# A change to a kernel

A Trainium2 kernel in raw Bass. Each change is traced through the code before it is run; then its result is given, and at the end why.

## The inputs

From the reference program:

~~~python
D_MODEL = 1024
BATCH = 1
SEQ = 256
DEPTH = 1
EPS = 1e-5
HYENA_WIDTH = D_MODEL // 2
SHORT_CONV = 3
FILTER_EMB_DIM = 17
FILTER_BANDS = (FILTER_EMB_DIM - 1) // 2
FILTER_HIDDEN = 64
DECAY_TARGET = 1e-2
FAST_DECAY_PCT = 0.3
SLOW_DECAY_PCT = 1.5
ATTN_HEADS = 4
ATTN_HEAD_DIM = 64
ATTN_V_DIM = 2 * ATTN_HEAD_DIM
ATTN_WIDTH = ATTN_HEADS * ATTN_V_DIM
Q_BLOCK = 128
N_BRANCHES = 2
IN_COLS = 3 * HYENA_WIDTH + 3 * ATTN_WIDTH + N_BRANCHES * D_MODEL
N_EXPERTS = 32
TOP_K = 4
D_EXPERT = D_MODEL
SWIGLU_LIMIT = 7.0
SWIGLU_ALPHA = 1.702
EXPERT_BLOCK = 256
kernel_name = "hybrid_hyena_diffattn_moe_adaln"
~~~

The reference program's inputs, by name, type and shape:

~~~text
x: float32 [1, 256, 1024]
c: float32 [1, 1024]
w_ada: float32 [1, 1024, 6144]
b_ada: float32 [1, 6144]
norm_mix_g: float32 [1, 1024]
w_in: float32 [1, 1024, 5120]
b_in: float32 [1, 5120]
hy_conv_w: float32 [1, 3, 1536]
hy_conv_b: float32 [1, 1536]
filt_w1: float32 [1, 17, 64]
filt_b1: float32 [1, 64]
filt_w2: float32 [1, 64, 64]
filt_b2: float32 [1, 64]
filt_w3: float32 [1, 64, 64]
filt_b3: float32 [1, 64]
filt_w4: float32 [1, 64, 1024]
filt_freq: float32 [1, 64]
hy_d_skip: float32 [1, 512]
lambda_qk: float32 [1, 4, 64]
attn_subln_g: float32 [1, 128]
w_hy_out: float32 [1, 512, 1024]
w_attn_out: float32 [1, 512, 1024]
w_mix_out: float32 [1, 1024, 1024]
norm_ffn_g: float32 [1, 1024]
w_router: float32 [1, 1024, 32]
b_router: float32 [1, 32]
w_gate_up: float32 [1, 32, 1024, 2048]
b_gate_up: float32 [1, 32, 2048]
w_down: float32 [1, 32, 1024, 1024]
b_down: float32 [1, 32, 1024]
final_norm_g: float32 [1024]
~~~

## The kernel

This version passes the check below. Parts that the changes do not touch are left out, as marked.

~~~python
import math
from contextlib import ExitStack
import concourse.bass as bass
# ... lines 4 to 9 stand in the diff
P = 128
D = 1024
L = 256
TT = L // P
KD = D // P
# ... lines 15 to 17 left out
E = 32
TOPK = 4
# ... lines 20 to 23 left out
EPS = 1e-5
LAM_INIT = 0.2
SLOPES = [2.0 ** (-8.0 * (h + 1) / HEADS) for h in range(HEADS)]
# ... lines 27 to 33 stand in the diff
TABW = _at
def host_tables():
    import numpy as np
    t = np.arange(L)
    f = np.arange(L)
    ang = 2.0 * np.pi * np.outer(t, f) / (2 * L)
    dft = np.concatenate([np.cos(ang), np.sin(ang)], axis=1)
    dft[:, L] = np.cos(np.pi * t)
    wt = np.full(2 * L, 2.0)
    wt[0] = wt[L] = 1.0
    inv = (dft * wt[None, :] / (2 * L)).T
    tl = np.linspace(0.0, 1.0, L, dtype=np.float32)[:, None]
    w = (np.float32(2.0 * math.pi) * np.arange(L, dtype=np.float32)[:, None] / np.float32(L)).astype(np.float32)
    fr = np.linspace(1e-4, 7, 8, dtype=np.float32)[None, :]
    z = np.concatenate([tl, np.cos(fr * w), -np.sin(fr * w)], axis=1)
    deltas = np.linspace(math.log(1e-2) / 1.5, math.log(1e-2) / 0.3, HW, dtype=np.float32)
    decay = np.exp(-tl * np.abs(deltas))
    back = decay.copy()
    back[0] = 0.0
    tab = np.zeros((P, TABW), np.float32)
    put = lambda n, v: tab.__setitem__((slice(None), slice(TAB[n][0], TAB[n][0] + TAB[n][1])), v)
    r = np.arange(P)
    put("ident", np.eye(P))
    put("tri", (r[:, None] < r[None, :]).astype(np.float32))
    put("iota", r[None, :])
# ... lines 59 to 65 stand in the diff
    dist = np.abs(np.arange(L)[:, None] - np.arange(L)[None, :]).reshape(TT, P, L)
    put("dist", dist.transpose(1, 0, 2).reshape(P, TT * L))
    c = lambda a: np.ascontiguousarray(a, np.float32)
    return {"t_small": tab, "t_dft": c(dft), "t_inv": c(inv), "t_z": c(z.T),
            "t_decay": c(np.stack([decay, back]))}
def build(nc, a, out):
    with ExitStack() as ctx:
# ... lines 73 to 77 left out
        for name, words in (
                ("ring", 24576), ("dft", 1024), ("inv", 1024), ("qm", 2048), ("ur", 12 * 258), ("uc", 3072),
                ("kf", 2560), ("x", 2048), ("adr", 1536), ("on", 512), ("xn", 2048), ("ht", 2048),
                ("kt", 1024), ("ve", 1024), ("sc", 1024), ("at", 512), ("ab", 512),
                ("g1b", 1024), ("g2b", 1024), ("gub", 1024),
                ("tab", TABW), ("prm", 128), ("prmT", 128), ("lam", 256), ("bv", 512), ("br", 32),
                ("cs", 256), ("modc", 48), ("tiny", 890)):
# ... lines 85 to 87 left out
        ps = ctx.enter_context(nc.psum_tensor("ps", [P, 8, 512], F32))
        def at(name, off=0, words=None):
            o, w = regions[name]
            words = w - off if words is None else words
            assert off + words <= w, name
            return arena[:, o + off:o + off + words]
        def tab(name):
            o, w = TAB[name]
            return at("tab", o, w)
# ... lines 97 to 99 left out
        ident, tri, iota, ones, lane = tab("ident"), tab("tri"), tab("iota"), tab("ones"), tab("lane32")
# ... lines 101 to 105 left out
        xn = at("xn").rearrange("p (t d) -> p t d", t=TT)
        gate_hy = at("xn").rearrange("p (c t) -> p c t", c=KD)
        hT = at("ht").rearrange("p (k t) -> p k t", k=KD)
# ... lines 109 to 111 left out
        merged = at("ur", 0, 2048).rearrange("p (c t) -> p c t", c=KD)
# ... lines 113 to 115 left out
        gate_at = [ucv[:, 8 + i, :] if i < 4 else at("ur", 2048 + 256 * (i - 4), 256) for i in range(KD)]
# ... lines 117 to 127 left out
        kT = at("kt").rearrange("p (h t) -> p h t", h=HEADS)
        ve = at("ve").rearrange("p (t e) -> p t e", t=TT)
        sc = [at("sc", 512 * j, 512).rearrange("p (c k) -> p c k", c=2) for j in range(2)]
        flat = [at("sc", 512 * j, 512) for j in range(2)]
        ab = [at("ab", 256 * j, 256) for j in range(2)]
        aT = [at("at", 256 * j, 256).rearrange("p (k q) -> p k q", k=TT) for j in range(2)]
        on = at("on")
        adr = [at("adr", 512 * g, 512) for g in range(3)]
        gain = at("at")
        prm, prmT = at("prm"), at("prmT")
        cs = at("cs").rearrange("p (k r) -> p k r", k=KD)
        wr = at("lam").rearrange("p (k e) -> p k e", k=KD)
# ... lines 140 to 146 stand in the diff
            o = tiny_at[0]
            tiny_at[0] += words
            return at("tiny", o, words)
        ss, rs, ss4 = tiny(2), tiny(2), tiny(4)
        lamcol, lam2, negm, sums, rinv, rlam = tiny(1), tiny(2), tiny(4), tiny(4), tiny(4), tiny(2)
        oss, ors, nwt = tiny(4), tiny(4), tiny(8)
# ... lines 153 to 160 stand in the diff
        pk = tiny(8).rearrange("p (k t) -> p k t", k=TOPK)
        M = tiny(64).rearrange("p (t e) -> p t e", t=TT)
        G = tiny(64).rearrange("p (t e) -> p t e", t=TT)
        nov, exc, inc, tmpe = tiny(32), tiny(48), tiny(32), tiny(32)
        cntT = at("sc", 384, 128)
        ef = tiny(ITEMS)
        ohI = tiny(ITEMS + 2)
        pairs_f = tiny(3)
        cmpI = at("kt", 0, 512).rearrange("p (i e) -> p i e", i=EXTRA)
        pos_k = at("sc", 0, 256).rearrange("p (k t e) -> p k t e", k=TOPK, t=TT)
        part = at("sc", 512, 256)
        wrk2 = at("sc", 768, 64).rearrange("p (t e) -> p t e", t=TT)
        rank = at("sc", 832, 64).rearrange("p (t e) -> p t e", t=TT)
        cntT2 = at("sc", 256, 128)
        GT = at("at", 0, 256)
        hTp = at("ht", 0, 1024).rearrange("p (k s) -> p k s", k=KD)
# ... lines 177 to 182 left out
        u_sb, s_sb, t_sb, g_sb = at("kt", 0, 512), at("kt", 512, 512), at("ve", 0, 512), at("ve", 512, 512)
        mask = at("cs", 0, 128).rearrange("p (i s) -> p i s", i=2)
        fin = at("xn").rearrange("p (t d) -> p t d", t=TT)
# ... lines 186 to 188 left out
        ang, turns = at("kt", 0, 256), at("kt", 256, 256)
        C_C, C_BHY, C_BQ, C_BK, C_BG, C_W, C_CB, C_DS, C_SG, C_F = 0, 8, 20, 24, 28, 44, 80, 92, 96, 97
# ... lines 191 to 194 left out
        names = """tab_in x_in prm_in filt_in decay_in dft_in inv_in ada_in lam_in bv_in br_in wr_in gain_in
            gub_in bd_in fg_in out_done res_ps bd_sb
            prm_zero qm_zero pad_zero prmT_ps prmT_sb sig_c silu_c
            f1_ps f2_ps f3_ps f4_ps ang_1 ang_2 ang_3 hid_1 hid_2 hid_3 filt_sb
            weighted x_sq xn_rdy xT_ps ada_used ada0_sb ada1_sb ada2_sb mc_ps
# ... lines 200 to 207 stand in the diff
        S = {n: sem(n) for n in names}
        s_front = [sem(f"front_in{j}") for j in range(6)]
        s_slot = [sem(f"slot_in{k}") for k in range(10)]
        s_last = [sem(f"last_down_in{c}") for c in range(4)]
        pj_bank = (0, 1, 4, 5)
        class Steps:
            def __init__(self, eng, s, base=0):
                self.eng, self.s, self.base, self.n = eng, s, base, 0
            def __call__(self, ins):
                ins.then_inc(self.s, 1)
                self.n += 1
                self.eng.wait_ge(self.s, self.base + self.n)
            def start(self, ins):
                ins.then_inc(self.s, 1)
                self.n += 1
        def sig(eng, ins, name, value):
            ins.then_inc(S[name], 1)
            eng.wait_ge(S[name], value)
# ... lines 226 to 233 left out
        blocks += [("in", j, 0) for j in range(6, 10)] + [("hy", 0, 0), ("att", 0, 0), ("mix", 0, 0), ("mix", 1, 0)]
# ... lines 235 to 269 left out
        fgB = slots[fixed_slot[A0]][:, 0:D]
# ... lines 271 to 273 left out
        def _(sp):
            def wait_used(b):
                kind, i, j = b
                if kind == "ada":
                    sp.wait_ge(S["ada_used"], 4 * i + j + 1)
# ... lines 279 to 285 stand in the diff
            sp.wait_ge(S["prm_zero"], 1)
            rows = lambda v: v.rearrange("(r n) -> r n", n=P)
            pieces = [(C_C, 8, rows(a["c"][0])), (C_BHY, 20, rows(a["b_in"][0, 0:2560])),
# ... lines 289 to 291 left out
            for r0, n, src in pieces:
                sp.dma_start(prm[r0:r0 + n, :], src).then_inc(S["prm_in"], 16)
            for r, name in ((C_F, "filt_b1"), (C_F + 1, "filt_b2"), (C_F + 2, "filt_b3"), (C_F + 3, "filt_freq")):
                sp.dma_start(prm[r:r + 1, 0:64], a[name]).then_inc(S["prm_in"], 16)
            for n, b in enumerate(blocks):
                if n >= 6:
                    wait_used(blocks[n - 6])
                sp.dma_start(block_view(b), block_source(b)).then_inc(s_front[n % 6], 16)
                if n == 0:
                    sp.dma_start(decay, a["t_decay"].rearrange("s (t p) c -> p s t c", p=P)).then_inc(S["decay_in"], 16)
                elif n == 2:
                    sp.dma_start(dft, a["t_dft"].rearrange("(t p) f -> p t f", p=P)).then_inc(S["dft_in"], 16)
            def gate_up(place_, expert, j):
# ... lines 305 to 307 left out
                sp.dma_start(dst, src).then_inc(landed, 16)
            def down(place_, expert, c):
# ... lines 310 to 312 left out
                sp.dma_start(dst, src).then_inc(landed, 16)
            wait_used(blocks[-6])
            gate_up(place(0, 0), 0, 0)
            sp.wait_ge(S["s_ps"], 2 * HEADS)
# ... lines 317 to 322 left out
            sp.wait_ge(S["pj_sb"], KD)
            down(place(0, DA + 1), 0, 1)
            sp.dma_start(b_down[0:E, :], a["b_down"][0]).then_inc(S["bd_in"], 16)
            wait_used(blocks[-2])
# ... lines 327 to 337 stand in the diff
            def pair_of(p, e_a, e_b):
                for j in range(NJ):
                    free(p, A0 + j)
                    gate_up(place(p, A0 + j), e_a, j)
                for c in range(NC):
                    if isinstance(p, int):
                        free(p, DA + c)
                    else:
                        sp.wait_ge(S["consumed"], used(p, c - 1))
# ... lines 347 to 354 left out
                else:
                    for c in range(4):
                        sp.wait_ge(S["consumed"], used(p, DA + c // 2 + 1))
                        sp.dma_start(piece(c), w_dn[bass.ds(e_b, 1), c // 2, :, 2048 * (c % 2):2048 * (c % 2 + 1)]
                                     .rearrange("o p n -> p (o n)")).then_inc(s_last[c], 16)
            def expert_of(index):
                return sp.value_load(table_i[0:1, bass.ds(index, 1)], min_val=0, max_val=E - 1)
# ... lines 362 to 366 left out
            sp.wait_ge(S["tables"], 2)
            n_pairs = sp.value_load(table_i[0:1, 48:49], min_val=E // 2, max_val=ITEMS // 2)
            with sp.Fori(FIXED, n_pairs) as p:
                pair_of(p, expert_of(p * 2), expert_of(p * 2 + 1))
            q = sp.value_load(table_i[0:1, 49:50], min_val=E // 2 - 1, max_val=ITEMS // 2 - 1)
            sp.wait_ge(S["consumed"], used(q, DA))
            sp.dma_start(fgB, a["final_norm_g"][:].partition_broadcast(P)).then_inc(S["fg_in"], 16)
            for t in range(TT):
                for h in range(2):
                    sp.wait_ge(S["fin_rdy"], 2 * t + h + 1)
                    sp.dma_start(out[0, t * P:(t + 1) * P, 512 * h:512 * (h + 1)], fin[:, t, 512 * h:512 * (h + 1)])\
                        .then_inc(S["out_done"], 16)
            sp.wait_ge(S["out_done"], 16 * TT * 2)
        @block.gpsimd
        def _(pool):
            nc.gpsimd.memset(prm, 0.0).then_inc(S["prm_zero"], 1)
            pool.wait_ge(S["filt_sb"], TT)
            nc.gpsimd.memset(at("qm"), 0.0).then_inc(S["qm_zero"], 1)
# ... lines 385 to 396 stand in the diff
            def bank(b, n=512, o=0):
                return ps[:, b, o:o + n]
            def front_in(b):
                n = where[b]
                pe.wait_ge(s_front[n % 6], 16 * (n // 6 + 1))
                return block_view(b)
            pe.wait_ge(S["tab_in"], 16)
            pe.wait_ge(S["prm_in"], 16 * 11)
            pe.transpose(bank(3, 128), prm, ident).then_inc(S["prmT_ps"], 1)
            pe.wait_ge(S["filt_in"], 16 * 5)
            mm(ps[0:64, 0, 0:256], w1[0:17, :], zT[0:17, :], start=True, stop=True).then_inc(S["f1_ps"], 1)
            pe.wait_ge(S["hid_1"], 1)
            mm(ps[0:64, 1, 0:256], w2[0:64, :], hid[0:64, :], start=True, stop=True).then_inc(S["f2_ps"], 1)
            pe.wait_ge(S["hid_2"], 1)
            mm(ps[0:64, 2, 0:256], w3[0:64, :], hid[0:64, :], start=True, stop=True).then_inc(S["f3_ps"], 1)
            def ada_first(b, js):
                for j in js:
                    w = front_in(("ada", 0, j))
                    for kk in range(2):
                        k = 2 * j + kk
                        for q in range(4):
                            last = mm(ps[32 * q:32 * q + 32, b, :], cs[:, k, :], w[:, kk, q * 512:(q + 1) * 512],
                                      start=(k == 0), stop=(k == KD - 1))
# ... lines 420 to 468 left out
            def unit(n):
                blk, half = n // 2, n % 2
# ... lines 471 to 557 left out
            last.then_inc(S["rb_ps"], 1)
            def attention_gate(i):
                m = i // 2
                if i % 2 == 0:
                    if m == 1:
                        pe.wait_ge(S["rb_sb"], 1)
# ... lines 564 to 574 left out
            for j in range(2 * HEADS + 1):
# ... lines 576 to 581 left out
                if j + 1 < KD:
                    attention_gate(j + 1)
            why, wat = front_in(("hy", 0, 0)), front_in(("att", 0, 0))
            def heads_turned(t):
                pe.wait_ge(S["on_rdy"], t + 1)
                for h in range(HEADS):
                    last = pe.transpose(bank(3, 128, h * 128), on[:, h * P:(h + 1) * P], ident)
                last.then_inc(S["oT_ps"], 1)
            def project(i, src, w, o):
                for k in range(CT):
                    last = mm(bank(pj_bank[i % 4], 256, o), w[:, k, i * P:(i + 1) * P], src[:, k, :],
# ... lines 593 to 602 left out
            pe.wait_ge(S["oT_sb"], TT)
            for i in range(KD):
                if i >= 4:
# ... lines 606 to 663 stand in the diff
            mm(bank(5, 32, 160), tri, M[:, 1, :], start=False, stop=True).then_inc(S["rank_ps"], 1)
            mm(bank(4, 32, 0), ones, M[:, 0, :], start=True, stop=False)
            mm(bank(4, 32, 0), ones, M[:, 1, :], start=False, stop=True)
            for t in range(TT):
                last = mm(ps[0:32, 4, 128:256], M[:, t, :], ones, start=(t == 0), stop=(t == TT - 1))
            last.then_inc(S["cnt_ps"], 1)
            def gather(p):
                pe.wait_ge(S["sel_rdy"], p + 1)
                for half in range(2):
                    b = 7 - half
                    for kk in range(4):
                        k = 4 * half + kk
                        for t in range(TT):
                            last = mm(bank(b, 128, kk * 128), xn[:, t, k * P:(k + 1) * P], Sel[:, t, :],
                                      start=(t == 0), stop=(t == TT - 1))
                    last.then_inc(S["ga_done"], 1)
            def gate_up(p, s):
                for h in range(2):
                    for b in range(2):
                        mm(ps[64 * h:64 * h + 64, 4 + b, :], mask[E * b:E * b + E, s, :],
                           sel_bias[E * b:E * b + E, h * 512:(h + 1) * 512], start=True, stop=False)
                first = B0 if s else A0
                for j in range(NJ):
                    w, landed, count = place(p, first + j)
                    pe.wait_ge(landed, count)
                    for kk in range(2):
# ... lines 690 to 696 left out
            def act_transpose():
                for j in range(4):
                    last = pe.transpose(bank(7, 128, j * 128), act_o[:, j * P:(j + 1) * P], ident)
                last.then_inc(S["tr_done"], 1)
            def down(pieces):
                n = KD // len(pieces)
                for c, (rows, landed, count) in enumerate(pieces):
                    pe.wait_ge(landed, count)
                    for qq in range(n):
                        q = n * c + qq
                        lhs = actT[:, q % 4, (q // 4) * 64:(q // 4) * 64 + 64]
                        for h in range(2):
                            last = mm(ps[64 * h:64 * h + 64, 6, :], lhs,
                                      rows[:, qq * D + h * 512:qq * D + (h + 1) * 512],
# ... lines 711 to 713 left out
            def scatter(stop):
                for t in range(TT):
                    for h in range(2):
                        last = mm(bank(2 * t + h), Pw[:, t, :], y[:, h * 512:(h + 1) * 512],
                                  start=False, stop=stop, skip_group_check=True)
                    if stop and t < TT - 1:
                        last.then_inc(S["sc_tile"], 1)
                last.then_inc(S["sc_done"], 1)
            def place_weights():
                for t in range(TT):
# ... lines 724 to 736 stand in the diff
            last.then_inc(S["gt_ps"], 1)
            pe.wait_ge(S["gt_sb"], 1)
            pe.wait_ge(S["bd_sb"], 1)
            for t in range(TT):
                for h in range(2):
                    mm(bank(2 * t + h), GT[0:E, t * P:(t + 1) * P], b_down[0:E, h * 512:(h + 1) * 512],
                       start=False, stop=False, skip_group_check=True)
# ... lines 744 to 747 left out
                down([place(p, DA + c) for c in range(NC)])
            def gate_up_b(p):
                gate_up(p, 1)
                pe.wait_ge(S["y_rdy"], p * 2 + 1)
                gather(p + 1)
            def down_b(p):
                pe.wait_ge(S["ga_sb"], p * 2 + 3)
                pe.wait_ge(S["act_rdy"], p * 2 + 2)
                act_transpose()
                pe.wait_ge(S["actT_rdy"], p * 2 + 2)
                pe.wait_ge(S["wt_rdy"], p + 1)
                place_weights()
                pe.wait_ge(S["ga_sb"], p * 2 + 4)
                if isinstance(p, int):
                    down([place(p, DB + c) for c in range(NC)])
                else:
                    down([(piece(c), s_last[c], p * 16 + 16 * (1 - FIXED)) for c in range(4)])
            down_a(0)
            gate_up_b(0)
# ... lines 767 to 778 left out
            pe.wait_ge(S["tables"], 2)
# ... lines 780 to 786 left out
        def _(act):
            A = nc.scalar.activation
# ... lines 789 to 809 left out
            def sine(n):
                act.wait_ge(S[f"ang_{n}"], 1)
                A(hid[0:64, :], ang[0:64, :], ACT.Sin).then_inc(S[f"hid_{n}"], 1)
# ... lines 813 to 815 left out
            for t in range(TT):
                A(xn[:, t, :], x[:, t, :], ACT.Square, accum_out=ss[:, t:t + 1]).then_inc(S["x_sq"], 1)
# ... lines 818 to 820 left out
            for b in range(2):
                act.dma_start(sel_bias[E * b:E * b + E, :], a["b_gate_up"][0, :, D * b:D * (b + 1)]).then_inc(S["gub_in"], 16)
            act.dma_start(at("br"), a["b_router"][0].partition_broadcast(P)).then_inc(S["br_in"], 16)
# ... lines 824 to 833 left out
            for k in range(KD // 2, KD):
                last = A(hT[:, k, :], ps[:, k // 2, (k % 2) * 256:(k % 2) * 256 + 256], ACT.Identity,
                         scale=modc[:, 0, 2 + k // 4, k % 4:k % 4 + 1], bias=modc[:, 0, k // 4, k % 4:k % 4 + 1])
            last.then_inc(S["h1_act"], 1)
            def evacuate(n):
                act.wait_ge(S["u_ps"], n + 1)
                for c in range(2):
# ... lines 841 to 844 left out
                    elif n < 8:
                        h = i - 12
                        for r in range(2):
                            last = A(qm[64 * r:64 * r + 64, h, r, :], src[64 * r:64 * r + 64, :], ACT.Identity,
                                     bias=col(C_BQ + h, 64 * r, 64 * r + 64))
# ... lines 850 to 858 left out
            for t in range(TT):
                act.wait_ge(S["vt_ps"], t + 1)
                A(vtc[:, t, :], ps[:, 3 + t, :], ACT.Copy).then_inc(S["vt_sb"], 1)
            for n in range(12, 16):
                evacuate(n)
            def every_partition(dst, g, q):
                for r in range(4):
                    last = A(dst[32 * r:32 * r + 32, :], adr[g][32 * q:32 * q + 32, :], ACT.Copy)
                last.then_inc(S["bc_sb"], 1)
# ... lines 868 to 870 left out
            for j in range(2 * HEADS):
                act.wait_ge(S["negm_rdy"], j + 1)
                for c in range(2):
                    last = A(sc[j % 2][:, c, :], sc[j % 2][:, c, :], ACT.Exp, scale=0.125,
                             bias=negm[:, 2 * (j % 2) + c:2 * (j % 2) + c + 1],
                             accum_out=sums[:, 2 * (j % 2) + c:2 * (j % 2) + c + 1])
# ... lines 877 to 880 left out
                if j % 2:
                    m = j // 2
                    act.wait_ge(S["u_ps"], 17 + m)
                    for c in range(2):
                        last = A(gate_at[2 * m + c], ps[:, m % 3, c * 256:(c + 1) * 256], ACT.Identity,
                                 bias=col(C_BG + 8 + 2 * m + c))
                    last.then_inc(S["u_sb"], 1)
                if j in (4, 7):
# ... lines 889 to 892 left out
                    A(at("bv"), ps[:, 6 + t, :], ACT.Square).then_inc(S["o_sq"], 1)
            for n, g in enumerate((at("uc", 2048, 1024), at("ur", 2048, 1024))):
                act.wait_ge(S["u_sb"], 16 + 2 * n)
                A(g, g, ACT.Sigmoid).then_inc(S["gat_rdy"], 1)
            act.wait_ge(S["s_ps"], 2 * HEADS)
# ... lines 898 to 924 stand in the diff
            def sigmoid(i):
                act.wait_ge(S["g_rdy"], i + 1)
                A(s_sb, g_sb, ACT.Sigmoid, scale=1.702).then_inc(S["sig_rdy"], 1)
# ... lines 928 to 940 stand in the diff
                sigmoid(p * 2 + 1)
                gathered(p + 1)
                act_copy(p * 2 + 1)
            pair_of(0)
            act.wait_ge(S["tables"], 2)
# ... lines 946 to 948 left out
            for t in range(TT):
# ... lines 950 to 953 left out
                for h in range(2):
                    A(junk[:, 512 * (2 * t + h):512 * (2 * t + h + 1)], ps[:, 2 * t + h, :], ACT.Square,
                      accum_out=ss4[:, 2 * t + h:2 * t + h + 1]).then_inc(S["fin_sq"], 1)
        @block.vector
        def _(v):
            V = nc.vector
            step = Steps(v, S["dve_step"])
            def rstd(dst, src, n, done=None):
                w = dst.shape[1]
                m, t = nwt[:, 0:w], nwt[:, 4:4 + w]
                step(V.tensor_scalar(m, src, 1.0 / n, EPS, ALU.mult, ALU.add))
                step(V.tensor_scalar(dst.bitcast(I32), m.bitcast(I32), -0.5, float(0x5F3759DF), ALU.mult, ALU.add))
                for n in range(3):
                    step(V.scalar_tensor_tensor(t, dst, -0.5, dst, ALU.mult, ALU.mult))
                    step(V.tensor_tensor(t, t, m, ALU.mult))
                    last = V.scalar_tensor_tensor(dst, t, 1.5, dst, ALU.add, ALU.mult)
                    if n < 2 or done is None:
                        step(last)
                if done is not None:
                    last.then_inc(done, 1)
# ... lines 974 to 1007 left out
            V.tensor_scalar(xn[:, 1, :], x[:, 1, :], rs[:, 1:2], None, ALU.mult).then_inc(S["xn_rdy"], 1)
# ... lines 1009 to 1046 left out
            def weigh_pair(g, pair):
                for j in (2 * pair, 2 * pair + 1):
# ... lines 1049 to 1051 left out
                    for kk in range(2):
                        c = cs[:, 2 * j + kk, 0:1]
                        if j % 2 == 0 and kk == 0:
                            total = w[:, 0, :]
                            ins = V.tensor_scalar(total, total, c, None, ALU.mult)
                        else:
                            ins = V.scalar_tensor_tensor(total, w[:, kk, :], c, total, ALU.mult, ALU.add)
                        if j % 2 and kk:
                            ins.then_inc(S["weighted"], 1)
# ... lines 1061 to 1076 left out
            for t in range(TT):
                v.wait_ge(S["u_ps"], 11 + t)
                V.tensor_tensor(ve[:, t, :], ps[:, (10 + t) % 3, :], at("bv"), ALU.add).then_inc(S["v_sb"], 1)
# ... lines 1080 to 1099 left out
            v.wait_ge(S["rb_ps"], 1)
            v.wait_ge(S["br_in"], 16)
            sig(v, V.tensor_tensor(at("br"), at("br"), ps[:, 1, 0:E], ALU.add), "rb_sb", 1)
            sig(v, V.tensor_tensor(wr_scaled, wr, gs_cols, ALU.mult), "rb_sb", 2)
# ... lines 1104 to 1132 left out
            def head_norm(t):
# ... lines 1134 to 1138 left out
                V.tensor_tensor(on.rearrange("p (h e) -> p h e", h=HEADS),
                                ps[:, 6 + t, :].rearrange("p (h e) -> p h e", h=HEADS),
                                ors.unsqueeze(2).to_broadcast([P, HEADS, P]), ALU.mult).then_inc(S["on_rdy"], 1)
# ... lines 1142 to 1157 left out
            for i in range(KD):
                v.wait_ge(S["pj_ps"], i + 1)
                v.wait_ge(S["gat_rdy"], i // 4 + 1)
                b = ps[:, pj_bank[i % 4], :]
                step(V.tensor_tensor(mt[:, 0:256], b[:, 0:256], gate_hy[:, i, :], ALU.mult))
# ... lines 1163 to 1197 stand in the diff
            step(V.tensor_copy(rank, ps[:, 5, 128:192].rearrange("p (t e) -> p t e", t=TT)))
            for t in range(TT):
                for e in range(2):
                    last = V.tensor_scalar(Sel[:, t, e * SLOTS:(e + 1) * SLOTS], iota[:, 0:SLOTS],
                                           rank[:, t, e:e + 1], M[:, t, e:e + 1], ALU.is_equal, ALU.mult)
# ... lines 1203 to 1207 left out
            def rows_of(p):
                src = ohI[:, bass.ds(p * 2, 2)] if not isinstance(p, int) else ohI[:, 2 * p:2 * p + 2]
                V.tensor_copy(mask, src.unsqueeze(2).to_broadcast([P, 2, SLOTS])).then_inc(S["mask_rdy"], 1)
            rows_of(0)
            def blocks_beyond(dst, cnt, tmp, signal=None):
                step(V.tensor_scalar(dst, cnt, 64.0, None, ALU.is_gt))
                for n, edge in enumerate((128.0, 192.0)):
                    step(V.tensor_scalar(tmp, cnt, edge, None, ALU.is_gt))
                    ins = V.tensor_tensor(dst, dst, tmp, ALU.add)
                    sig(v, ins, signal, n + 1) if signal else step(ins)
            v.wait_ge(S["cnt_ps"], 1)
            blocks_beyond(cntT2[0:E, :], ps[0:E, 4, 128:256], cntT[0:E, :], "cnt_sb")
            blocks_beyond(nov, ps[:, 4, 0:32], tmpe)
            def positions():
                step(V.tensor_tensor(inc, exc[:, 0:E], nov, ALU.add))
                step(V.tensor_tensor(tmpe, exc[:, 0:E], tab("item")[:, 0:E], ALU.subtract))
# ... lines 1224 to 1239 left out
            def select(st):
                for k in range(TOPK):
                    for t in range(TT):
                        s = pk[:, k, t:t + 1]
                        if k == 0:
                            ins = V.tensor_scalar(Sel[:, t, :], iota, s, None, ALU.is_equal)
                        else:
                            ins = V.scalar_tensor_tensor(Sel[:, t, :], iota, s, Sel[:, t, :], ALU.is_equal, ALU.add)
                        if k == TOPK - 1 and t == TT - 1:
                            ins.then_inc(S["sel_rdy"], 1)
                        else:
                            st(ins)
            def weigh(st):
                for k in range(TOPK):
                    for t in range(TT):
                        dst = Wt if k == 0 else Wtmp
                        st(V.tensor_scalar(dst[:, t, :], iota, pk[:, k, t:t + 1], gk[:, k, t:t + 1],
                                           ALU.is_equal, ALU.mult))
                    if k == TOPK - 1:
# ... lines 1259 to 1263 left out
            def y_copy(done, s):
                v.wait_ge(S["consumed"], done)
                for h in range(2):
# ... lines 1267 to 1284 stand in the diff
            step(V.tensor_tensor(gsum, gsum, gexp[:, 2, :], ALU.add))
            step(V.tensor_tensor(gsum, gsum, gexp[:, 3, :], ALU.add))
            step(V.reciprocal(gden, gsum))
            step(V.tensor_tensor(gk, gexp, gden.unsqueeze(1).to_broadcast([P, TOPK, TT]), ALU.mult))
            for k in range(TOPK):
                g2 = gk[:, k, :].unsqueeze(2).to_broadcast([P, TT, E])
                if k == 0:
                    sig(v, V.tensor_tensor(G, oh[:, 0, :, :], g2, ALU.mult), "g_all", 1)
                else:
                    step(V.tensor_tensor(wrk, oh[:, k, :, :], g2, ALU.mult))
                    sig(v, V.tensor_tensor(G, G, wrk, ALU.add), "g_all", k + 1)
            step(V.tensor_tensor(cmpI, inc.unsqueeze(1).to_broadcast([P, EXTRA, E]),
                                 tab("item")[:, 0:EXTRA].unsqueeze(2).to_broadcast([P, EXTRA, E]), ALU.is_le))
            step(V.tensor_reduce(ef[:, E:ITEMS], cmpI, AX.X, ALU.add))
            step(V.tensor_scalar(ef[:, E:ITEMS], ef[:, E:ITEMS], float(E - 1), None, ALU.min))
            step(V.memset(ohI[:, ITEMS:ITEMS + 2], 0.0))
            step(V.tensor_scalar(ohI[:, E:ITEMS], ef[:, E:ITEMS], lane, None, ALU.is_equal))
            step(V.tensor_scalar(tmpe[:, 0:8], tab("odd"), exc[:, 40:41], None, ALU.is_le))
            step(V.tensor_reduce(pairs_f[:, 0:1], tmpe[:, 0:8], AX.X, ALU.add))
            step(V.tensor_scalar(pairs_f[:, 0:1], pairs_f[:, 0:1], float(E // 2), None, ALU.add))
            sig(v, V.tensor_copy(table_i[0:1, 0:ITEMS], ef[0:1, :]), "tables", 1)
# ... lines 1306 to 1312 stand in the diff
                if isinstance(p, int):
                    activate(0, used(0, DA), st)
                else:
# ... lines 1316 to 1321 left out
                v.wait_ge(S["ga_done"], p * 2 + 2)
# ... lines 1323 to 1330 left out
            v.wait_ge(S["tables"], 2)
            n_pairs = v.value_load(table_i[0:1, 48:49], min_val=E // 2, max_val=ITEMS // 2)
            PER = 2 * 2 + (TOPK * TT + TOPK - 2) + 1 + (TOPK * TT - 1)
# ... lines 1334 to 1365 left out
~~~

## The check

Each version is built for the chip and then run in the instruction-level simulator with its race detector on. The run must end, and the outputs must be finite and agree with the reference within bounds. A version can fail by a data race, a semaphore race, a deadlock, NaN or inf, wrong values, a read of memory that it has not written, or a refusal by the build. The simulator fills memory that was never written with NaN and refuses most reads of bytes that still belong to an earlier tile.

## Change 1, to the kernel above

~~~diff
--- before.py
+++ after.py
@@ -4,6 +4,7 @@
 from concourse import mybir
 F32 = mybir.dt.float32
 I32 = mybir.dt.int32
+U32 = mybir.dt.uint32
 ALU = mybir.AluOpType
 ACT = mybir.ActivationFunctionType
 AX = mybir.AxisListType
@@ -27,7 +28,7 @@
 TWO_PI = 2.0 * math.pi
 TAB = {}
 _at = 0
-for _name, _w in (("ident", P), ("tri", P), ("iota", P), ("ones", P), ("lane", 1), ("lane32", 1), ("erev", E), ("odd", 8), ("quad", E),
+for _name, _w in (("ident", P), ("tri", P), ("iota", P), ("ones", P), ("lane", 1), ("lane32", 1), ("odd", 8), ("quad", E),
                   ("item", ITEMS), ("dist", TT * L)):
     TAB[_name] = (_at, _w)
     _at += _w
@@ -59,7 +60,6 @@
     put("ones", 1.0)
     put("lane", r[:, None])
     put("lane32", r[:, None] % E)
-    put("erev", E - np.arange(E)[None, :])
     put("odd", 1 + 2 * np.arange(8)[None, :])
     put("quad", (r[:, None] % E == np.arange(E)[None, :]).astype(np.float32))
     put("item", np.arange(ITEMS)[None, :])
@@ -140,7 +140,9 @@
         wr_scaled = at("cs").rearrange("p (k e) -> p k e", k=KD)
         modc = at("modc").rearrange("p (g q j) -> p g q j", g=3, q=4)
         gate1B, gate2B = at("g1b"), at("g2b")
-        shB, gsB = at("kt"), at("ve")
+        gs2 = lambda k: modc[:, 2, k // 4, k % 4:k % 4 + 1]
+        sh2 = lambda k: modc[:, 1, 2 + k // 4, k % 4:k % 4 + 1]
+        x1 = at("xn").rearrange("p (t d) -> p t d", t=TT)
         sel_bias = at("gub")
         tiny_at = [0]
         def tiny(words):
@@ -153,8 +155,9 @@
         log = tiny(64).rearrange("p (t e) -> p t e", t=TT)
         oh = tiny(256).rearrange("p (k t e) -> p k t e", k=TOPK, t=TT)
         wrk = tiny(64).rearrange("p (t e) -> p t e", t=TT)
-        topv = tiny(8).rearrange("p (k t) -> p k t", k=TOPK)
-        km = tiny(2)
+        top8 = tiny(16).rearrange("p (t k) -> p t k", t=TT)
+        where8 = tiny(16).rearrange("p (t k) -> p t k", t=TT)
+        which = tiny(8).rearrange("p (k t) -> p k t", k=TOPK)
         gexp = tiny(8).rearrange("p (k t) -> p k t", k=TOPK)
         gsum, gden = tiny(2), tiny(2)
         gk = tiny(8).rearrange("p (k t) -> p k t", k=TOPK)
@@ -200,8 +203,8 @@
             mc_sb h1_sb h1_act kA_ps kN_ps kB_ps kA_sb kf_done
             u_ps u_sb v_sb vT_rdy vt_ps vt_sb V_ps Y_rdy yT_ps yhy_rdy lam_a lam_e
             s_ps s_sb negm_rdy exp_done a_rdy aT_ps aT_sb o_ps o_sq on_rdy oT_ps oT_sb
-            rb_ps rb_sb pj_ps pj_sb gat_rdy mix_ps x1_rdy x2_rdy x1_sq rs_rdy xs_rdy x1T_ps bc_sb
-            x1T_dve x1T_act part_ps part_sb log_ps top_rdy top_exp m_rdy rank_ps cnt_ps cnt_sb ex_ps g_all gt_ps gt_sb tables h2_rdy
+            rb_ps rb_sb pj_ps pj_sb gat_rdy mix_ps x1_rdy x2_rdy x1_sq rs_rdy xs_rdy x1T_ps bc_sb x1T_sb exc_sb
+            log_ps top_rdy top_exp m_rdy rank_ps cnt_ps cnt_sb ex_ps g_all gt_ps gt_sb tables top_sb
             consumed tr_done sc_done ga_done pt_done
             g_rdy sig_rdy act_rdy actT_rdy y_rdy ga_sb pt_sb sel_rdy wt_rdy mask_rdy
             sc_tile fin_sq fin_rdy dve_step act_step dve_loop pool_step""".split()
@@ -279,7 +282,7 @@
                 elif kind == "in":
                     sp.wait_ge(S["u_ps"], 2 * i + 2)
                 elif kind == "mix":
-                    sp.wait_ge(S["mix_ps"], i + 3)
+                    sp.wait_ge(S["mix_ps"], 1 if i == 0 else 5)
                 else:
                     sp.wait_ge(S["pj_ps"], KD)
             sp.dma_start(at("tab"), a["t_small"]).then_inc(S["tab_in"], 16)
@@ -327,11 +330,9 @@
             gate_up(place(0, B0), 1, 0)
             wait_used(blocks[-1])
             gate_up(place(0, B0 + 1), 1, 1)
-            sp.wait_ge(S["mix_ps"], 4)
             gate_up(place(0, B0 + 2), 1, 2)
-            sp.wait_ge(S["res_ps"], 1)
-            sp.wait_ge(S["xs_rdy"], TT)
-            sp.wait_ge(S["bc_sb"], 8)
+            sp.wait_ge(S["x1_rdy"], 5)
+            sp.wait_ge(S["bc_sb"], 4)
             gate_up(place(0, B0 + 3), 1, 3)
             def free(p, i):
                 sp.wait_ge(S["consumed"], used(p, i - NS + 1))
@@ -385,12 +386,6 @@
             pool.wait_ge(S["kB_ps"], 2)
             nc.gpsimd.memset(uraw[:, :, 0:1], 0.0).then_inc(S["pad_zero"], 1)
             nc.gpsimd.memset(uraw[:, :, 257:258], 0.0).then_inc(S["pad_zero"], 1)
-            pool.wait_ge(S["bc_sb"], 6)
-            for t in range(TT):
-                pool.wait_ge(S["xs_rdy"], t + 1)
-                nc.gpsimd.tensor_tensor(xn[:, t, :], xn[:, t, :], gsB, ALU.mult).then_inc(S["pool_step"], 1)
-                pool.wait_ge(S["pool_step"], t + 1)
-                nc.gpsimd.tensor_tensor(xn[:, t, :], xn[:, t, :], shB, ALU.add).then_inc(S["h2_rdy"], 1)
         @block.tensor
         def _(pe):
             mm = pe.matmul
@@ -606,58 +601,59 @@
                     pe.wait_ge(S["pj_sb"], i - 3)
                     project(i, y_hyT, why, 0)
                 project(i, y_atT, wat, 256).then_inc(S["pj_ps"], 1)
+            mix = [front_in(("mix", i, 0)) for i in range(2)]
+            def mixed(t, c0, n, k):
+                return mm(bank(7 if c0 == 768 else 2 * t + c0 // 512, n), merged[:, k, t * P:(t + 1) * P],
+                          mix[k // 4][:, k % 4, c0:c0 + n], start=(k == 0), stop=(k == KD - 1), skip_group_check=True)
             pe.wait_ge(S["pj_sb"], 6)
-            mix = [front_in(("mix", i, 0)) for i in range(2)]
-            def mixed(t, h, k):
-                return mm(bank(2 * t + h), merged[:, k, t * P:(t + 1) * P], mix[k // 4][:, k % 4, h * 512:(h + 1) * 512],
-                          start=(k == 0), stop=(k == KD - 1))
-            for k in range(KD):
+            for k in range(4):
+                mixed(0, 0, 512, k)
+                mixed(0, 512, 512, k)
+                mixed(1, 0, 512, k)
+                mixed(1, 512, 256, k)
+                last = mixed(1, 768, 256, k)
+            last.then_inc(S["mix_ps"], 1)
+            for k in range(4, KD):
                 if k >= 6:
                     pe.wait_ge(S["pj_sb"], k + 1)
                 for h in range(2):
-                    last = mixed(0, h, k)
+                    last = mixed(0, 512 * h, 512, k)
             last.then_inc(S["mix_ps"], 1)
-            for k in range(KD):
-                last = mixed(1, 0, k)
+            for k in range(4, KD):
+                last = mixed(1, 0, 512, k)
             last.then_inc(S["mix_ps"], 1)
-            def residual_turned(b, t, half):
-                for kk in range(4):
-                    k = 4 * half + kk
-                    last = pe.transpose(bank(b, 128, kk * 128), x[:, t, k * P:(k + 1) * P], ident)
+            turned_bank = ((4, 5), (6, 5))
+            def residual_turned(t, ks):
+                for k in ks:
+                    last = pe.transpose(bank(turned_bank[t][k // 4], 128, (k % 4) * 128), x1[:, t, k * P:(k + 1) * P], ident)
+                return last
+            def router(t, ks):
+                for k in ks:
+                    last = mm(bank(4, E, 256 + E * t), hT[:, k, t * P:(t + 1) * P], wr_scaled[:, k, :],
+                              start=(k == 0), stop=(k == KD - 1))
                 return last
             pe.wait_ge(S["x1_rdy"], 2)
-            residual_turned(4, 0, 0)
-            residual_turned(5, 0, 1).then_inc(S["x1T_ps"], 1)
-            for k in range(KD):
-                last = mixed(1, 1, k)
-                if k % 4 == 3:
-                    last.then_inc(S["mix_ps"], 1)
+            residual_turned(0, range(KD)).then_inc(S["x1T_ps"], 1)
+            for k in range(4, KD):
+                last = mixed(1, 512, 256, k)
+            last.then_inc(S["mix_ps"], 1)
             pe.wait_ge(S["x1_rdy"], 3)
-            residual_turned(6, 1, 0).then_inc(S["x1T_ps"], 1)
-            def router_parts(t):
-                for kk in range(2):
-                    for q in range(4):
-                        last = mm(ps[32 * q:32 * q + 32, 4, 0:P], wr_scaled[:, 2 * q + kk, :],
-                                  hT[:, 2 * q + kk, t * P:(t + 1) * P], start=(kk == 0), stop=(kk == 1))
-                last.then_inc(S["part_ps"], 1)
-            def router_sum(t):
-                pe.wait_ge(S["part_sb"], t + 1)
-                return mm(bank(5, E, E * t), part[:, t * P:(t + 1) * P], tab("quad"), start=True, stop=True)
+            residual_turned(1, range(4)).then_inc(S["x1T_ps"], 1)
+            for k in range(4, KD):
+                last = mixed(1, 768, 256, k)
+            last.then_inc(S["mix_ps"], 1)
             pe.wait_ge(S["rb_sb"], 2)
-            pe.wait_ge(S["x1T_dve"], 1)
-            router_parts(0)
-            pe.wait_ge(S["x1_rdy"], 4)
-            residual_turned(7, 1, 1).then_inc(S["x1T_ps"], 1)
-            router_sum(0)
-            pe.wait_ge(S["x1T_dve"], 2)
-            pe.wait_ge(S["x1T_act"], 1)
-            router_parts(1)
-            router_sum(1).then_inc(S["log_ps"], 1)
+            pe.wait_ge(S["x1T_sb"], 2)
+            router(0, range(KD))
+            pe.wait_ge(S["x1_rdy"], 5)
+            residual_turned(1, range(4, KD)).then_inc(S["x1T_ps"], 1)
+            pe.wait_ge(S["x1T_sb"], 4)
+            router(1, range(KD)).then_inc(S["log_ps"], 1)
             for t in range(TT):
                 for h in range(2):
-                    last = mm(bank(2 * t + h), ident, x[:, t, h * 512:(h + 1) * 512],
+                    last = mm(bank(2 * t + h), ident, x1[:, t, h * 512:(h + 1) * 512],
                               start=True, stop=False, skip_group_check=True)
-            last.then_inc(S["res_ps"], 1)
+                last.then_inc(S["res_ps"], 1)
             pe.wait_ge(S["m_rdy"], 1)
             mm(bank(5, 32, 128), tri, M[:, 0, :], start=True, stop=True)
             mm(bank(5, 32, 160), ones, M[:, 0, :], start=True, stop=False)
@@ -724,13 +720,14 @@
                     last = pe.transpose(bank(7, 128, t * 128), Wt[:, t, :], ident)
                 last.then_inc(S["pt_done"], 1)
             pe.wait_ge(S["gub_in"], 32)
-            pe.wait_ge(S["h2_rdy"], TT)
+            pe.wait_ge(S["xs_rdy"], TT)
             gather(0)
             pe.wait_ge(S["cnt_sb"], 2)
-            mm(bank(5, 48, 384), cntT2[0:E, :], tri[0:E, 0:48], start=True, stop=True).then_inc(S["ex_ps"], 1)
+            pe.wait_ge(S["ga_sb"], 2)
+            mm(bank(6, 48, 384), cntT2[0:E, :], tri[0:E, 0:48], start=True, stop=True).then_inc(S["ex_ps"], 1)
             pe.wait_ge(S["mask_rdy"], 1)
-            pe.wait_ge(S["ga_sb"], 2)
             gate_up(0, 0)
+            pe.wait_ge(S["exc_sb"], 1)
             pe.wait_ge(S["g_all"], TOPK)
             for t in range(TT):
                 last = pe.transpose(ps[0:32, 6, 128 * t:128 + 128 * t], G[:, t, :], ident)
@@ -898,27 +895,26 @@
             act.wait_ge(S["o_ps"], 2 * HEADS)
             act.wait_ge(S["ada2_sb"], 2)
             for h in range(2):
-                every_partition(shB[:, 512 * h:512 * (h + 1)], 1, 2 + h)
-            for h in range(2):
-                every_partition(gsB[:, 512 * h:512 * (h + 1)], 2, h)
-            for h in range(2):
                 every_partition(gate2B[:, 512 * h:512 * (h + 1)], 2, 2 + h)
-            def row_squares(t):
-                act.wait_ge(S["x1_rdy"], 2 * t + 2)
-                A(xn[:, t, :], x[:, t, :], ACT.Square, accum_out=ss[:, t:t + 1]).then_inc(S["x1_sq"], 1)
+            def row_squares(t, h, ready):
+                act.wait_ge(S["x1_rdy"], ready)
+                A(at("ve" if t else "kt", 512 * h, 512), x1[:, t, 512 * h:512 * (h + 1)], ACT.Square,
+                  accum_out=ss4[:, 2 * t + h:2 * t + h + 1]).then_inc(S["x1_sq"], 1)
             def rows_over_norm(t):
-                act.wait_ge(S["rs_rdy"], t + 1)
-                A(xn[:, t, :], x[:, t, :], ACT.Copy, scale=rs[:, t:t + 1]).then_inc(S["xs_rdy"], 1)
-            def part_copy(t):
-                act.wait_ge(S["part_ps"], t + 1)
-                A(part[:, t * P:(t + 1) * P], ps[:, 4, 0:P], ACT.Copy).then_inc(S["part_sb"], 1)
-            row_squares(0)
+                act.wait_ge(S["rs_rdy"], 1)
+                act.wait_ge(S["res_ps"], t + 1)
+                A(xn[:, t, :], x1[:, t, :], ACT.Copy, scale=rs[:, t:t + 1]).then_inc(S["xs_rdy"], 1)
+            def columns_in(t, half):
+                act.wait_ge(S["x1T_ps"], 1 + t + half * t)
+                A(hT[:, 4 * half:4 * half + 4, t * P:(t + 1) * P],
+                  ps[:, 5, :].rearrange("p (k t) -> p k t", k=4), ACT.Copy).then_inc(S["x1T_sb"], 1)
+            row_squares(0, 0, 1)
+            row_squares(0, 1, 2)
+            columns_in(0, 1)
+            row_squares(1, 0, 3)
+            row_squares(1, 1, 5)
+            columns_in(1, 1)
             rows_over_norm(0)
-            act.wait_ge(S["x1T_ps"], 2)
-            A(hT[:, 0:4, P:2 * P], ps[:, 6, :].rearrange("p (k t) -> p k t", k=4), ACT.Copy).then_inc(S["x1T_act"], 1)
-            part_copy(0)
-            row_squares(1)
-            part_copy(1)
             rows_over_norm(1)
             act.wait_ge(S["top_rdy"], 1)
             A(gexp, gexp, ACT.Exp).then_inc(S["top_exp"], 1)
@@ -928,13 +924,19 @@
             def act_copy(i):
                 act.wait_ge(S["tr_done"], i + 1)
                 A(actT.rearrange("p j s -> p (j s)"), ps[:, 7, :], ACT.Copy).then_inc(S["actT_rdy"], 1)
+            def gathered_half(p, half):
+                act.wait_ge(S["ga_done"], p * 2 + (half + 1))
+                for kk in range(4):
+                    k = 4 * half + kk
+                    last = A(hTp[:, k, :], ps[:, 7 - half, kk * P:(kk + 1) * P], ACT.Identity,
+                             scale=gs2(k), bias=sh2(k))
+                last.then_inc(S["ga_sb"], 1)
+            gathered_half(0, 1)
             act.wait_ge(S["gt_ps"], 1)
             A(GT[0:E, :], ps[0:E, 6, 0:256], ACT.Copy).then_inc(S["gt_sb"], 1)
             def gathered(p):
                 for half in range(2):
-                    act.wait_ge(S["ga_done"], p * 2 + (half + 1))
-                    A(hTp[:, 4 * half:4 * half + 4, :].rearrange("p k s -> p (k s)"), ps[:, 7 - half, :], ACT.Copy)\
-                        .then_inc(S["ga_sb"], 1)
+                    gathered_half(p, half)
             def pair_of(p):
                 sigmoid(p * 2)
                 act_copy(p * 2)
@@ -1163,35 +1165,40 @@
                 step(V.tensor_tensor(mt[:, 256:512], b[:, 256:512], gate_at[i], ALU.mult))
                 sig(v, V.tensor_tensor(merged[:, i, :], mt[:, 0:256], mt[:, 256:512], ALU.add), "pj_sb", i + 1)
             v.wait_ge(S["bc_sb"], 2)
-            for t in range(TT):
-                for h in range(2):
-                    v.wait_ge(S["mix_ps"], 1 if t == 0 else 2 + 2 * h)
-                    step(V.tensor_tensor(flat[0], ps[:, 2 * t + h, :], gate1B[:, 512 * h:512 * (h + 1)], ALU.mult))
-                    xs = x[:, t, 512 * h:512 * (h + 1)]
-                    sig(v, V.tensor_tensor(xs, xs, flat[0], ALU.add), "x1_rdy", 2 * t + h + 1)
-                v.wait_ge(S["x1T_ps"], 2 * t + 1)
-                if t == 0:
-                    step(V.tensor_copy(hT[:, 0:4, 0:P], ps[:, 4, :].rearrange("p (k t) -> p k t", k=4)))
-                V.tensor_copy(hT[:, 4:8, t * P:(t + 1) * P], ps[:, 5 + 2 * t, :].rearrange("p (k t) -> p k t", k=4))\
-                    .then_inc(S["x1T_dve"], 1)
-                v.wait_ge(S["x1_sq"], t + 1)
-                rstd(rs[:, t:t + 1], ss[:, t:t + 1], D, S["rs_rdy"])
+            def residual(t, c0, n, ready, count):
+                v.wait_ge(S["mix_ps"], ready)
+                b = 7 if c0 == 768 else 2 * t + c0 // 512
+                step(V.tensor_tensor(flat[0][:, 0:n], ps[:, b, 0:n], gate1B[:, c0:c0 + n], ALU.mult))
+                sig(v, V.tensor_tensor(x1[:, t, c0:c0 + n], x[:, t, c0:c0 + n], flat[0][:, 0:n], ALU.add), "x1_rdy", count)
+            def columns_in(t, ready):
+                v.wait_ge(S["x1T_ps"], ready)
+                V.tensor_copy(hT[:, 0:4, t * P:(t + 1) * P], ps[:, 4 + 2 * t, :].rearrange("p (k t) -> p k t", k=4))\
+                    .then_inc(S["x1T_sb"], 1)
+            residual(0, 0, 512, 2, 1)
+            residual(0, 512, 512, 2, 2)
+            residual(1, 0, 512, 3, 3)
+            columns_in(0, 1)
+            residual(1, 512, 256, 4, 4)
+            residual(1, 768, 256, 5, 5)
+            columns_in(1, 2)
+            v.wait_ge(S["x1_sq"], 4)
+            step(V.tensor_tensor(ss, ss4.rearrange("p (t h) -> p t h", t=TT)[:, :, 0],
+                                 ss4.rearrange("p (t h) -> p t h", t=TT)[:, :, 1], ALU.add))
+            rstd(rs, ss, D, S["rs_rdy"])
             v.wait_ge(S["log_ps"], 1)
-            v.wait_ge(S["rs_rdy"], TT)
-            for t in range(TT):
-                step(V.scalar_tensor_tensor(log[:, t, :], ps[:, 5, E * t:E * t + E], rs[:, t:t + 1], at("br"),
+            v.wait_ge(S["rs_rdy"], 1)
+            for t in range(TT):
+                step(V.scalar_tensor_tensor(log[:, t, :], ps[:, 4, 256 + E * t:256 + E * t + E], rs[:, t:t + 1], at("br"),
                                             ALU.mult, ALU.add))
-            for k in range(TOPK):
-                step(V.tensor_reduce(topv[:, k, :], log, AX.X, ALU.max))
-                for t in range(TT):
-                    ins = V.scalar_tensor_tensor(wrk[:, t, :], log[:, t, :], topv[:, k, t:t + 1], tab("erev"),
-                                                 ALU.is_ge, ALU.mult)
-                    step.start(ins) if t == 0 else step(ins)
-                step(V.tensor_reduce(km, wrk, AX.X, ALU.max))
-                step(V.tensor_tensor(oh[:, k, :, :], wrk, km.unsqueeze(2).to_broadcast([P, TT, E]), ALU.is_equal))
-                if k < TOPK - 1:
-                    step(V.scalar_tensor_tensor(log, oh[:, k, :, :], -3.0e38, log, ALU.mult, ALU.add))
+            for t in range(TT):
+                step(V.max(top8[:, t, :], log[:, t, :]))
+            for t in range(TT):
+                step(V.max_index(where8[:, t, :].bitcast(U32), top8[:, t, :], log[:, t, :]))
+            step(V.tensor_copy(which, where8[:, :, 0:TOPK].rearrange("p t k -> p k t").bitcast(U32)))
+            step(V.tensor_tensor(oh, iota[:, 0:E].unsqueeze(1).unsqueeze(1).to_broadcast([P, TOPK, TT, E]),
+                                 which.unsqueeze(3).to_broadcast([P, TOPK, TT, E]), ALU.is_equal))
             sig(v, V.tensor_reduce(M, oh.rearrange("p k t e -> p t e k"), AX.X, ALU.add), "m_rdy", 1)
+            topv = top8[:, :, 0:TOPK].rearrange("p t k -> p k t")
             sig(v, V.tensor_tensor(gexp, topv, topv[:, 0, :].unsqueeze(1).to_broadcast([P, TOPK, TT]), ALU.subtract),
                 "top_rdy", 1)
             v.wait_ge(S["rank_ps"], 1)
@@ -1267,18 +1274,15 @@
                     last = V.tensor_tensor(y[64 * s:64 * s + 64, 512 * h:512 * (h + 1)], ps[64 * h:64 * h + 64, 6, :],
                                            gate2B[64 * h:64 * h + 64, 512 * h:512 * (h + 1)], ALU.mult)
                 last.then_inc(S["y_rdy"], 1)
-            def gathered(p):
-                for half in range(2):
-                    v.wait_ge(S["ga_done"], p * 2 + (half + 1))
-                    if half:
-                        v.wait_ge(S["ex_ps"], 1)
-                        step(V.tensor_copy(exc, ps[:, 5, 384:432]))
-                    V.tensor_copy(hTp[:, 4 * half:4 * half + 4, :].rearrange("p k s -> p (k s)"), ps[:, 7 - half, :])\
-                        .then_inc(S["ga_sb"], 1)
             def placed(p):
                 v.wait_ge(S["pt_done"], p + 1)
                 V.tensor_copy(Pw.rearrange("p t q -> p (t q)"), ps[:, 7, 0:256]).then_inc(S["pt_sb"], 1)
-            gathered(0)
+            v.wait_ge(S["ga_done"], 1)
+            for k in range(4):
+                last = V.tensor_scalar(hTp[:, k, :], ps[:, 7, k * P:(k + 1) * P], gs2(k), sh2(k), ALU.mult, ALU.add)
+            last.then_inc(S["ga_sb"], 1)
+            v.wait_ge(S["ex_ps"], 1)
+            sig(v, V.tensor_copy(exc, ps[:, 6, 384:432]), "exc_sb", 1)
             positions()
             v.wait_ge(S["top_exp"], 1)
             step(V.tensor_tensor(gsum, gexp[:, 0, :], gexp[:, 1, :], ALU.add))
@@ -1306,7 +1310,7 @@
             for n in range(1, 3):
                 step(V.tensor_scalar(pairs_f[:, n:n + 1], pairs_f[:, 0:1], -float(n), None, ALU.add))
             sig(v, V.tensor_copy(table_i[0:1, 48:51], pairs_f[0:1, 0:3]), "tables", 2)
-            v.wait_ge(S["bc_sb"], 8)
+            v.wait_ge(S["bc_sb"], 4)
             v.wait_ge(S["bd_in"], 16)
             sig(v, V.tensor_tensor(b_down[0:E, :], b_down[0:E, :], gate2B[0:E, :], ALU.mult), "bd_sb", 1)
             def pair_of(p, st):
~~~

### Trace

1. Hunks in order.
- `U32` added; the `erev` table dropped (32 words less in `tab`).
- `shB`/`gsB` dropped; `gs2`, `sh2` are columns of `modc`; `x1` is region `xn`.
- `tiny`: `top8` 16, `where8` 16, `which` 8 replace `topv` 8 and `km` 2.
- Semaphores: `x1T_sb`, `exc_sb`, `top_sb` in; `x1T_dve`, `x1T_act`, `part_*`, `h2_rdy` out.
- SP: mix release counts 1 and 5; the last prefetch waits `x1_rdy` 5, `bc_sb` 4.
- Pool: scale and shift of `xn` removed.
- PE: mix in five groups (banks 0-3, 7), transposes to banks 4, 5, 6, router to bank 4 columns 256 up, `ex_ps` in bank 6.
- ACT: squares to `kt`/`ve`, `columns_in`, in-place `rows_over_norm`, `gathered_half`.
- DVE: `residual`, `columns_in`, `max`/`max_index`, a scaled gather copy.

2. Space. The arena shrinks by 32 words. In `tiny` the printed allocations before `log` sum to 41; `log` to `gk` take 444, giving 485; `pk`, `M`, `G` give 621; `nov`, `exc`, `inc`, `tmpe` give 765. `cmpI` has 512 words for EXTRA*32, so EXTRA=16 and ITEMS=48; `ef`, `ohI`, `pairs_f` add 101, giving 866 of 890. `table_i` is declared on a left-out line, so whether it also draws from `tiny` is open.

3. Do mix counts match? Increments: 1 after k<4 of everything, 2 after bank 0/1, 3 after bank 2, 4 after bank 3, 5 after bank 7. DVE waits 2, 2, 3, 4, 5. Block mix 0 holds k 0..3 and is released at 1; mix 1 at 5. Each accumulating bank has one group, so the `start` of bank 7 cannot clear bank 3's bits. Banks 0 and 1 were last read for projections 4 and 5, covered by `pj_sb` 6. Matches.

4. `x1` over `gate_hy`: DVE reads `gate_hy` for i=7 before its `sig` on `pj_sb` 8, then writes `x1`. The same engine waits between, so the aliasing is ordered.

5. In-place `rows_over_norm(t)`: PE's reads of `x1[:, t]` end with the identity matmuls, and `res_ps` rises once per t. ACT waits `res_ps` t+1. The transposes precede these in PE order. ACT's own squares are covered by `x1_sq` 4 through `rs_rdy`. Closed by `act.wait_ge(S["res_ps"], t + 1)`.

6. `bc_sb`: two calls for `gate1B`, two for `gate2B`, total 4; every wait at 8 became 4. The square outputs overwrite `kt` and `ve` after `s_ps` 8 and `o_ps` 8, waited by ACT. Both agree.

7. `x1T_sb` now has two producers. DVE increments in `columns_in(0, 1)` (D0) and `columns_in(1, 2)` (D1). ACT increments in `columns_in(0, 1)` (A0) and `columns_in(1, 1)` (A1). PE waits `pe.wait_ge(S["x1T_sb"], 2)` before `router(0, range(KD))`, which needs D0 (hT k 0..3) and A0 (hT k 4..7). Can another pair reach 2?

8. D1 needs `residual(1, 768, 256, 5, 5)`, so `mix_ps` 5, and `x1T_ps` 2. PE issues the last mix matmul with its increment, and the transpose group for `x1T_ps` 2, before it reaches the wait on `x1T_sb`. PE has no earlier wait here on ACT's A0. DVE between D0 and D1 waits only on `mix_ps`, `x1T_ps` and its own steps. Nothing orders A0 before D1.

9. A0 sits on ACT behind `row_squares(0, 0, 1)` and `row_squares(0, 1, 2)`, and before them the `gate2B` copies. If ACT is slow there, D0 + D1 make 2 while A0 is absent. A1 needs `x1T_ps` 3, which PE raises only after this wait, so the meeting pairs are {D0, A0} and {D0, D1}.

10. Does a second wait repair it? `rb_sb` 2 is raised by DVE long before. `x1_rdy` 5 comes from DVE and says nothing of ACT. With {D0, D1}, router(0) reads `hT[:, 4:8, 0:128]` unwritten by ACT, and `residual_turned(1, range(4, KD))` writes bank 5 while A0 reads it. The Trainium skill's PSUM page makes an engine pair on one bank and quadrant a collision. The wait at 4 requires all four increments, so it is unambiguous, but it stands later. The removed version had `x1T_dve` and `x1T_act` apart, so neither of its counts had this ambiguity.

11. Other shared counters. `ga_sb` 2 for p=0: DVE raises it once, ACT once; ACT's next needs `ga_done` 3, which comes after PE passed this wait. Unambiguous. DVE reads `nov` from bank 4 before its `ga_sb` increment, so `gate_up(0, 0)` into bank 4 is ordered.

12. Bank 6: `ex_ps` is written after `ga_sb` 2, so ACT's read is finished; DVE copies it and raises `exc_sb`; PE waits `exc_sb` 1 before transposing `G` there. Logits in bank 4 are read before `m_rdy`, and the count matmuls follow `m_rdy`. Ordered.

13. Top-4: `max` fills 8 values per t, `max_index` 8 indices written as uint32, `which` converts them to float. Each is followed by a `step`. `oh` has three free dimensions and shape [P, 4, 2, 32]; `M` sums over k. Values look sound. Empty gather slots now hold `sh2` instead of a bare shift row from zero input; the placement weights for them are zero. `gs2`'s content depends on left-out `modc` lines, though the index layout agrees with h1's.

14. Weighing. The fault in the printed lines is the wait on `x1T_sb` at 2, which ACT's and DVE's increments can satisfy in different combinations. It is a property of the dependence graph, independent of which engine happens to be quicker. The data race on `hT` or bank 5 is its consequence and occurs only on some schedules. A `tiny` overflow remains possible but rests on an unseen line. The forecast is a semaphore race.

Verdict before the run: it fails with a semaphore race (chance of passing: 17 in 100).

### Result

The version failed with a semaphore race.

~~~text
SemaphoreRace: DVE (I-4938) increments semaphore 191:x1T_sb from 2 to 3 and is not ordered after PE (I-1395)'s wait for it >= 2, which can be met by Activation (I-4219) (incremented it to 1) and also by this update: on hardware the wait may pass after either.
~~~

## Trying a fix

Steps 7 to 9 found it: DVE's second `columns_in` raises `x1T_sb` from 2 to 3, unordered against PE's wait for 2 and Activation's increment to 1. A repair must count each producer separately; waiting for 4 earlier would deadlock, since Activation's second copy needs a later PE transpose.

~~~diff
--- before.py
+++ after.py
@@ -204,5 +204,5 @@
             u_ps u_sb v_sb vT_rdy vt_ps vt_sb V_ps Y_rdy yT_ps yhy_rdy lam_a lam_e
             s_ps s_sb negm_rdy exp_done a_rdy aT_ps aT_sb o_ps o_sq on_rdy oT_ps oT_sb
-            rb_ps rb_sb pj_ps pj_sb gat_rdy mix_ps x1_rdy x2_rdy x1_sq rs_rdy xs_rdy x1T_ps bc_sb x1T_sb exc_sb
+            rb_ps rb_sb pj_ps pj_sb gat_rdy mix_ps x1_rdy x2_rdy x1_sq rs_rdy xs_rdy x1T_ps bc_sb x1T_dve x1T_act exc_sb
             log_ps top_rdy top_exp m_rdy rank_ps cnt_ps cnt_sb ex_ps g_all gt_ps gt_sb tables top_sb
             consumed tr_done sc_done ga_done pt_done
@@ -644,9 +644,11 @@
             last.then_inc(S["mix_ps"], 1)
             pe.wait_ge(S["rb_sb"], 2)
-            pe.wait_ge(S["x1T_sb"], 2)
+            pe.wait_ge(S["x1T_dve"], 1)
+            pe.wait_ge(S["x1T_act"], 1)
             router(0, range(KD))
             pe.wait_ge(S["x1_rdy"], 5)
             residual_turned(1, range(4, KD)).then_inc(S["x1T_ps"], 1)
-            pe.wait_ge(S["x1T_sb"], 4)
+            pe.wait_ge(S["x1T_dve"], 2)
+            pe.wait_ge(S["x1T_act"], 2)
             router(1, range(KD)).then_inc(S["log_ps"], 1)
             for t in range(TT):
@@ -908,5 +910,5 @@
                 act.wait_ge(S["x1T_ps"], 1 + t + half * t)
                 A(hT[:, 4 * half:4 * half + 4, t * P:(t + 1) * P],
-                  ps[:, 5, :].rearrange("p (k t) -> p k t", k=4), ACT.Copy).then_inc(S["x1T_sb"], 1)
+                  ps[:, 5, :].rearrange("p (k t) -> p k t", k=4), ACT.Copy).then_inc(S["x1T_act"], 1)
             row_squares(0, 0, 1)
             row_squares(0, 1, 2)
@@ -1174,5 +1176,5 @@
                 v.wait_ge(S["x1T_ps"], ready)
                 V.tensor_copy(hT[:, 0:4, t * P:(t + 1) * P], ps[:, 4 + 2 * t, :].rearrange("p (k t) -> p k t", k=4))\
-                    .then_inc(S["x1T_sb"], 1)
+                    .then_inc(S["x1T_dve"], 1)
             residual(0, 0, 512, 2, 1)
             residual(0, 512, 512, 2, 2)
~~~

Each new semaphore has one producer, whose second increment follows its first, so count 1 names one copy and count 2 both. Both first copies precede `router(0, range(KD))` and the rewrite of bank 5. The names still number one fewer than before the change. `ga_sb` keeps its two producers, but both its first increments precede the third. Wrong values or another race behind left-out lines remain possible; none shows in the printed code. Chance of passing: 83 in 100.

The patched version passed the check.

The pass confirms that the patch cures the fault and that nothing hidden behind it fails the check; the patched version was not run on a chip. The order added is the one the copies needed, and it gives up only one extra semaphore. The later wait, for all four increments, was already unambiguous; its split follows the renaming and was not tested alone. The try was too strict in saying that a repair must count each producer separately. By the code, waiting for `x1T_sb` at 3 before `router(0, range(KD))` would also be unambiguous, because ACT's second copy needs a transpose that PE issues only after that wait; it would hold this router for DVE's second copy as well (not run).

## Why change 1 failed

Where each increment adds 1, as here, a wait for at least a count names its producers only if every other increment is ordered after the wait, or after the increments that the wait counted. Here the rule fails because nothing orders DVE's second copy after PE's wait, or after ACT's first copy. Before the change, `x1T_dve` and `x1T_act` were separate semaphores.

A chip can be harmed on a schedule with ACT late (not run). By the code, `router(0, range(KD))` would read `hT` columns that ACT has not written, and `residual_turned(1, range(4, KD))` could write bank 5 while ACT reads it. The Trainium skill's PSUM page calls that a collision, in which the reader mostly gets wrong data.

The trace in hindsight. The forecast was right, and by the real cause. Steps 7 to 9 decided it: they name DVE's second copy as the update that can replace ACT's first.

Step 13 is false where it says that empty slots held "a bare shift row from zero input". In the earlier kernel scale and shift were applied to `xn` before the gather, and `hTp` was a plain copy, so an empty slot held 0. It now holds `sh2`.

The `tiny` doubt of steps 2 and 14 is settled: the failing version itself passed the build, with its `off + words <= w` assert, and the patched version, with the same allocations, passed the check. Step 2 rested there on a left-out line, as did step 13 on `gs2`'s content and step 6 on the two `gate1B` copies.

To carry over. When a semaphore has more than one producer, list for each wait the increments that it means to count, and then every other increment. Where each increment adds 1, one that is ordered neither after the wait nor after the counted increments can stand in for a missing one.
